# A change to a kernel

A Trainium2 kernel in raw Bass. Each change is traced through the code before it is run; then its result is given, and at the end why.

## The inputs

From the reference program:

~~~python
D_MODEL = 1024
BATCH = 1
SEQ = 128
DEPTH = 1
DEC_BATCH = 1
DEC_SEQ = 1024
PAST_LEN = 128
GRID_W = 64
POOL_GROUPS = 4
POOL_GROUP_DIM = D_MODEL // 8
POOL_DIM = POOL_GROUPS * POOL_GROUP_DIM
POOL_WINDOWS = (2, 4, 8, 16)
DN_HEADS = 8
DN_HEAD_DIM = D_MODEL // DN_HEADS
DN_DIM = DN_HEADS * DN_HEAD_DIM
CONV_K = 5
CHUNK = 64
N_BRANCH = 2
N_EXPERTS = 16
EXPERT_DIM = D_MODEL
EC_FACTOR = 2
EPS = 1e-6
OFF_POOL = 0
OFF_Q = OFF_POOL + POOL_DIM
OFF_K = OFF_Q + DN_DIM
OFF_V = OFF_K + DN_DIM
OFF_G = OFF_V + DN_DIM
OFF_BETA = OFF_G + DN_DIM
OFF_ALPHA = OFF_BETA + 2 * DN_HEADS
OFF_MERGE = OFF_ALPHA + 2 * DN_HEADS
IN_COLS = OFF_MERGE + N_BRANCH * D_MODEL
kernel_name = "hybrid_pool_deltanet_ec_diffusion_step"
_drawn_inputs = setup_inputs
def setup_inputs(seed: int = 0) -> dict:
    key = jax.random.key(seed)
    ks = jax.random.split(key, 26)
    f32 = jnp.float32
    def nrm(k, shape, scale):
        return jax.random.normal(k, shape, f32) * scale
    st_shape = (DEC_BATCH, DEPTH, DN_HEADS, DN_HEAD_DIM, DN_HEAD_DIM)
    a_log = jnp.log(jax.random.uniform(ks[10], (DEPTH, 2, DN_HEADS), f32, 1.0, 16.0))
    dt = jax.random.uniform(ks[11], (DEPTH, 2, DN_HEADS), f32, 1e-3, 1e-1)
    dt_bias = dt + jnp.log(-jnp.expm1(-dt))
    return {
        "x_prompt": nrm(ks[0], (BATCH, SEQ, D_MODEL), 1.0),
        "x_sample": nrm(ks[1], (DEC_BATCH, DEC_SEQ, D_MODEL), 1.0),
        "state_dn_fwd": nrm(ks[2], st_shape, 0.5),
        "state_dn_bwd": nrm(ks[3], st_shape, 0.5),
        "c": nrm(ks[4], (DEC_BATCH, D_MODEL), 1.0),
        "c_ctx": nrm(ks[5], (D_MODEL,), 1.0),
        "ada_w": nrm(ks[6], (DEPTH, D_MODEL, 6 * D_MODEL), 0.02),
        "ada_b": nrm(ks[7], (DEPTH, 6 * D_MODEL), 0.02),
        "norm1_g": 1.0 + nrm(ks[8], (DEPTH, D_MODEL), 0.05),
        "norm2_g": 1.0 + nrm(ks[9], (DEPTH, D_MODEL), 0.05),
        "w_in": nrm(ks[12], (DEPTH, D_MODEL, IN_COLS), D_MODEL ** -0.5),
        "pool_w": nrm(ks[13], (DEPTH, POOL_GROUPS, POOL_GROUP_DIM, POOL_GROUP_DIM), POOL_GROUP_DIM ** -0.5),
        "pool_scale": 1.0 + nrm(ks[14], (DEPTH, POOL_DIM), 0.1),
        "pool_proj": nrm(ks[15], (DEPTH, POOL_DIM, D_MODEL), POOL_DIM ** -0.5),
        "dn_conv": nrm(ks[16], (DEPTH, CONV_K, 3 * DN_DIM), CONV_K ** -0.5),
        "dn_a_log": a_log,
        "dn_dt_bias": dt_bias,
        "dn_onorm_g": 1.0 + nrm(ks[17], (DEPTH, DN_HEAD_DIM), 0.05),
        "dn_proj": nrm(ks[18], (DEPTH, DN_DIM, D_MODEL), DN_DIM ** -0.5),
        "w_out": nrm(ks[19], (DEPTH, D_MODEL, D_MODEL), D_MODEL ** -0.5),
        "router_w": nrm(ks[20], (DEPTH, D_MODEL, N_EXPERTS), D_MODEL ** -0.5),
        "exp_w_gate": nrm(ks[21], (DEPTH, N_EXPERTS, D_MODEL, EXPERT_DIM), D_MODEL ** -0.5),
        "exp_w_up": nrm(ks[22], (DEPTH, N_EXPERTS, D_MODEL, EXPERT_DIM), D_MODEL ** -0.5),
        "exp_w_down": nrm(ks[23], (DEPTH, N_EXPERTS, EXPERT_DIM, D_MODEL), EXPERT_DIM ** -0.5),
        "final_norm_g": 1.0 + nrm(ks[24], (D_MODEL,), 0.05),
    }
def setup_inputs(seed=0):
    import zlib
    import numpy as np
    out = dict(_drawn_inputs(seed))
    spreads = {}
    factors = {'state_dn_fwd': 6.441,
     'state_dn_bwd': 5.19,
     'norm2_g': 3.198,
     'pool_scale': 2.74,
     'dn_onorm_g': 7.294}
    for name, (base, spread) in spreads.items():
        noise = np.random.default_rng([zlib.crc32(name.encode()), seed]).standard_normal(out[name].shape)
        drawn = base * np.exp(spread * noise) if base else spread * noise
        out[name] = jnp.asarray(drawn.astype(out[name].dtype))
    for name, factor in factors.items():
        out[name] = (out[name] * factor).astype(out[name].dtype)
    return out
~~~

## The kernel

This version passes the check below. Parts that the changes do not touch are left out, as marked.

~~~python
from contextlib import ExitStack
import numpy as np
import concourse.bass as bass
from concourse import mybir
ALU = mybir.AluOpType
ACT = mybir.ActivationFunctionType
F32 = mybir.dt.float32
F16 = mybir.dt.float16
U32 = mybir.dt.uint32
AX_X = mybir.AxisListType.X
P = 128
D = 1024
KD = D // P
CTX, LAT = 128, 1024
T = CTX + LAT
NT = T // P
H = 8
# ... lines 18 to 23 left out
E = 16
CAP_L, CAP_C = 2 * LAT // E, 2 * CTX // E
CAP = CAP_L + CAP_C
NQ = 4
QD = D // NQ
QROWS = NQ * CAP_C
EPS = 1e-6
OFF_POOL = 0
# ... lines 32 to 37 left out
OFF_MERGE = OFF_ALPHA + 2 * H
# ... lines 39 to 41 left out
SIDE_LOOP = 2 * (H - 1)
PW = CTX + LAT + 4 * PAD
CW = PW - 2 * PAD
LAT0 = CTX + 2 * PAD
LN_EXP = "natural_log_exp_and_others"
ROW_ADA_B, ROW_NORM1, ROW_PSCALE, ROW_ONORM, ROW_CCTX, ROW_C = 0, 48, 56, 60, 61, 69
# ... lines 48 to 57 stand in the diff
def build(nc, a, out_p, out_s, out_sf, out_sb, dbg=None, stop=99):
    ctx = ExitStack()
    with ctx:
        sems = {}
        def sem(name):
            if name not in sems:
                sems[name] = ctx.enter_context(nc.semaphore(name))
            return sems[name]
        def reach(step):
            return sem(next(f"{e}_once" for e, steps in ONCE.items() if step in steps)), 1
        def at_step(step):
            e = next(e for e, steps in ONCE.items() if step in steps)
            return sem(f"{e}_once"), ONCE[e].index(step) + 1
        dve_steps = [0]
        WORDS = (nc.sbuf_usable_end - nc.sbuf_base) // 4 - 64
        arena = ctx.enter_context(nc.sbuf_tensor("arena", [P, WORDS], F32))
        banks = [ctx.enter_context(nc.psum_tensor(f"bank{i}", [P, 512], F32)) for i in range(8)]
        at_word = [0]
        def take(n):
            o = at_word[0]
            at_word[0] += n
            assert at_word[0] <= WORDS, (at_word[0], WORDS)
            return arena[:, o:o + n]
        mod_dram = nc.dram_tensor("mod_dram", (2, 6 * D), F32).ap()
        b_dram = nc.dram_tensor("b_dram", (H * P, T), F32).ap()
        g_dram = nc.dram_tensor("g_dram", (2 * H, T), F32).ap()
        h2_dram = nc.dram_tensor("h2_dram", (T, D), F32).ap()
        x2_dram = nc.dram_tensor("x2_dram", (T, D), F32).ap()
        side_dram = nc.dram_tensor("side_dram", (SIDE * P, T), F32).ap()
        ident, ones, tri_f, tri_b = (take(P) for _ in range(4))
# ... lines 88 to 99 left out
        PERSIST = at_word[0]
        hT = take(KD * T)
        hT3 = hT.rearrange("p (k t) -> p k t", k=KD)
        BT_AT = at_word[0]
# ... lines 104 to 106 left out
        at_word[0] = BT_AT
        x_all = take(NT * D).rearrange("p (t d) -> p t d", t=NT)
        at_word[0] = HEADS_AT
        ada_slot = [take(KD * D).rearrange("p (k n) -> p k n", k=KD) for _ in range(2)]
        rows_in = take(P)
# ... lines 112 to 176 left out
        def modulate_x(act):
            act.wait_ge(*at_step("modT_ready"))
            for j, (c, k, half_) in enumerate(H_USES):
                act.wait_ge(sem("xT_filled"), j + 1)
                n, at = (CTX, 0) if c == 0 else (512, CTX + 512 * half_)
# ... lines 182 to 205 left out
            nc.tensor.transpose(banks[0][:, 128:128 + CONV_ROWS], convr_in[0:CONV_ROWS, :], ident[0:CONV_ROWS, 0:CONV_ROWS]).then_inc(*reach("cols_T"))
# ... lines 207 to 210 left out
            nc.tensor.transpose(banks[0][:, 256:288], mod_r1[0:32, :], ident[0:32, 0:32]).then_inc(*reach("mod1_T"))
# ... lines 212 to 235 left out
            nc.tensor.transpose(banks[0][:, 0:2 * KD], mod_r2[0:2 * KD, :], ident[0:2 * KD, 0:2 * KD]).then_inc(*reach("mod2_T"))
# ... lines 237 to 259 left out
        def dve1(dve):
            n = dve_steps
            def step(ins):
                n[0] += 1
                ins.then_inc(sem("dve_step"), 1)
                dve.wait_ge(sem("dve_step"), n[0])
# ... lines 266 to 323 left out
        at_word[0] = BT_AT
# ... lines 325 to 329 left out
        half = lambda: v3(take(T // 2).bitcast(F16))
        grow = [take(T) for _ in range(2)]
# ... lines 332 to 341 left out
        S = [[take(P) for _ in range(2)] for _ in range(2)]
# ... lines 343 to 346 left out
        HEADS_END = at_word[0]
        at_word[0] = BT_AT + ATTN_AT
        bT3 = take(KD * T).rearrange("p (k t) -> p k t", k=KD)
        at_word[0] = BT_AT
# ... lines 351 to 380 left out
        SPAN = ((0, CTX), (CTX, 512), (CTX + 512, 512))
# ... lines 382 to 395 left out
        def project(pe, h, order, name, k):
            span = int(name[1])
            at, n = SPAN[span]
            place = order.index(name) + 1 if order is FIRST else unit_at(h, name)
            if k == 0:
                if span == 0:
                    if name[0] in MAT:
                        pe.wait_ge(sem(f"w_in{MAT[name[0]]}"), 16 if order is FIRST else 16 * (h + 2))
                    else:
                        x = "ABCDEF".index(name[0])
                        pe.wait_ge(sem(f"w_side_in{x % 2}"), 16 * (h + 1 + x // 2))
                if not (order is FIRST and place <= 2):
                    pe.wait_ge(sem("pj_drained"), place - 2)
            w = w_head[MAT[name[0]]] if name[0] in MAT else w_side["ABCDEF".index(name[0]) % 2]
            ins = nc.tensor.matmul(unit_bank(order, name)[:, 0:n], w[:, k, :], hT3[:, k, at:at + n], start=(k == 0), stop=(k == KD - 1))
            if k == KD - 1:
                ins.then_inc(sem("pj_filled"), 1)
# ... lines 413 to 419 left out
        def evac_unit(act, h, order, name, place=None):
            span = int(name[1])
            at, n = SPAN[span]
# ... lines 423 to 430 left out
            else:
# ... lines 432 to 434 left out
                dst = side[x % 2][:, at:at + n]
            nc.scalar.activation(dst, bank[:, 0:n], ACT.Copy).then_inc(sem("pj_drained"), 1)
        def load_side(sp, tile):
            col = OFF_MERGE + tile * P if not (isinstance(tile, int) and tile >= 2 * KD) else OFF_POOL + (tile - 2 * KD) * P
            par = tile % 2 if isinstance(tile, int) else None
            sp.dma_start(w_side[par], a["w_in"][0].rearrange("(k p) n -> p k n", p=P)[:, :, col:col + P]).then_inc(sem(f"w_side_in{par}"), 16)
        def load_side_loop(sp, h, x):
            sp.dma_start(w_side[x], a["w_in"][0].rearrange("(k p) n -> p k n", p=P)[:, :, bass.ds(OFF_MERGE + (2 * h + x) * P, P)]).then_inc(sem(f"w_side_in{x}"), 16)
        def store_side(sp, h, name, tile, x):
            sp.wait_ge(sem("pj_drained"), unit_at(h, name))
            rows = side_dram[tile * P:(tile + 1) * P, :] if isinstance(tile, int) else side_dram[bass.ds(tile * P, P), :]
            sp.dma_start(rows, side[x]).then_inc(sem(f"side_out{x}"), 16)
        def load_w(sp, h, j):
            off = (OFF_Q, OFF_K, OFF_V, OFF_G)[j]
# ... lines 449 to 456 stand in the diff
                sp.dma_start((out_sf, out_sb)[d].rearrange("b l h k v -> (b l h k) v")[bass.ds(h * P, P), :], S[d][0]).then_inc(sem(f"S_out{d}"), 16)
        def store_b(sp, h):
            sp.wait_ge(sem("b_ready"), h + 1)
            sp.dma_start(b_dram[bass.ds(h * P, P), :], kq_flat[1]).then_inc(sem("b_out"), 16)
        def sync4(sp):
# ... lines 462 to 502 left out
        def body_pe(pe, h, last_h=False):
# ... lines 504 to 521 left out
            for d, name in enumerate(("kk", "kq")):
                if d == 1:
                    pe.wait_ge(sem("q_normed"), h + 1)
                for g in range(3):
                    drained(pe, h, d, name, g)
                    for i in range(3):
                        at = tcol(3 * g + i)
# ... lines 529 to 579 left out
            scan_fills = [(t, i) for t in range(NT) for i in range(3)]
            scan_fills = [scan_fills[j * len(scan_fills) // n_fills] for j in range(n_fills)]
            for t in range(NT):
                for d in range(2):
                    s, ti = S[d][min(t, 1)], tile_at(d, t)
# ... lines 585 to 591 stand in the diff
                    pe.wait_ge(sem(f"R_ready{d}"), h * NT + t + 1)
                    nc.tensor.matmul(TRI[d][1][:, 0:P], Yf[d][:, tile_at(d, t), :], scan[:, 0, d, :], start=True, stop=True).then_inc(sem(f"vn_filled{d}"), 1)
                fill(scan_fills.count((t, 1)))
                for d in range(2):
                    s, ti = S[d][min(t, 1)], tile_at(d, t)
# ... lines 597 to 600 left out
                    nc.tensor.matmul(TRI[d][2][:, 0:P], grow[d][:, ti * P:(ti + 1) * P], s, start=True, stop=False)
# ... lines 602 to 605 left out
            for g in range(3):
                for i in range(3):
                    last = nc.tensor.transpose(TRI[0][g][:, i * P:(i + 1) * P], kq[0][:, 3 * g + i, :], ident)
# ... lines 609 to 611 left out
        def body_act(act, h, last_h=False):
# ... lines 613 to 615 left out
            def silu(j):
# ... lines 617 to 626 left out
                else:
# ... lines 628 to 630 left out
                    nc.scalar.activation(dm_flat[j][:, CTX:T], qkvg[j][:, LAT0:LAT0 + LAT], ACT.Square).then_inc(sem("sq_ready"), 1)
# ... lines 632 to 641 left out
            for d in range(2):
                for b, (at, n) in enumerate(SPAN):
                    filled(act, h, d, ("nq", "nk")[d], b)
                    nc.scalar.activation(dm_flat[d][:, at:at + n], TRI[d][b][:, 0:n], ACT.Ln, bias=eps_c).then_inc(sem(f"drained{d}_act"), 1)
# ... lines 646 to 677 left out
            for lv, b in enumerate(LEVELS):
# ... lines 679 to 681 left out
                done = (("B2",), ("C0",), ("C1",), (), ("C2",), ()) if last_h else (("A2",), (), ("v1",), ("v2",), (), ("B1",))
# ... lines 683 to 702 left out
            nc.scalar.activation(orow, orow, ACT.Exp, scale=-0.5).then_inc(sem("o_rstd"), 1)
        def conv_tap(dve, h, j, tap):
# ... lines 705 to 708 left out
            w = conv_w[:, bass.ds(tap * 3 * H + j * H + h, 1)]
            if tap == 0:
                ins = nc.vector.tensor_scalar(qkvg[j][:, 0:CW], raw[j][:, 0:CW], w, None, ALU.mult)
            else:
                ins = nc.vector.scalar_tensor_tensor(qkvg[j][:, 0:CW], raw[j][:, tap:tap + CW], w, qkvg[j][:, 0:CW], ALU.mult, ALU.add)
            ins.then_inc(sem("tap_done" if tap < TAPS - 1 else "conv_done"), 1)
        def body_dve(dve, h, last_h=False):
            for tap in range(TAPS):
                conv_tap(dve, h, 1, tap)
            for d, name in ((1, "k_normed"), (0, "q_normed")):
                dve.wait_ge(sem("rnorm"), 2 * h + 2 - d)
                nc.vector.tensor_tensor(qkvg[d][:, 0:CTX], qkvg[d][:, 0:CTX], dm_flat[d][:, 0:CTX], ALU.mult)
                nc.vector.tensor_tensor(qkvg[d][:, LAT0:LAT0 + LAT], qkvg[d][:, LAT0:LAT0 + LAT], dm_flat[d][:, CTX:T], ALU.mult).then_inc(sem(name), 1)
            for g in range(3):
# ... lines 723 to 729 stand in the diff
                                                   tab["gc"][:, t, bass.ds(h + d * H, 1)], 0.0, ALU.subtract, ALU.min)
                last.then_inc(sem("gdiff"), 1)
            for d in range(2):
                dve.wait_ge(sem("decay_masked"), 2 * h + d + 1)
                all_drained(dve, h, 0, "kk")
                for g in range(3):
                    nc.vector.tensor_tensor(Yf[d][:, 3 * g:3 * g + 3, :], kq[0][:, 3 * g:3 * g + 3, :], dm[d][:, 3 * g:3 * g + 3, :], ALU.mult).then_inc(sem("lt_ready"), 1)
            for d in range(2):
                nc.vector.tensor_copy(Xs[d], ident_h.unsqueeze(1).to_broadcast([P, NT, P])).then_inc(sem("X_eye"), 1)
            for d in range(2):
                for g in range(3):
                    filled(dve, h, d, "LT", g)
                    nc.vector.tensor_tensor(Yf[d][:, 3 * g:3 * g + 3, :], TRI[d][g][:, 0:384].rearrange("p (t c) -> p t c", t=3),
                                            tab["nbeta"][:, 3 * g:3 * g + 3, bass.ds(h + d * H, 1)].to_broadcast([P, 3, P]), ALU.mult).then_inc(sem(f"drained{d}_dve"), 1)
            for d in range(2):
                dve.wait_ge(sem("grow_exp"), 2 * h + d + 1)
                nc.vector.tensor_tensor(grow[d][:, 0:CTX], qT[:, 0:CTX], grow[d][:, 0:CTX], ALU.mult)
                nc.vector.tensor_tensor(grow[d][:, CTX:T], qT[:, LAT0:LAT0 + LAT], grow[d][:, CTX:T], ALU.mult).then_inc(sem("qd_ready"), 1)
            dve.wait_ge(sem("X_eye"), 2 * h + 2)
            for d in range(2):
                for g in range(3):
                    dve.wait_ge(sem("nL_ready"), 6 * h + 3 * d + g + 1)
                    alone(dve)
                    nc.vector.copy_predicated(Xs[d][:, 3 * g:3 * g + 3, :], masks[:, d, 0, :].unsqueeze(1).to_broadcast([P, 3, P]), nL[d][:, 3 * g:3 * g + 3, :]).then_inc(sem("X_init"), 1)
# ... lines 754 to 766 left out
            for d in range(2):
                for g in range(3):
                    filled(dve, h, d, "fix", g)
                    nc.vector.tensor_tensor(flat(Yf[d], g), TRI[d][g][:, 0:384], flat(Ys[d], g), ALU.add).then_inc(sem(f"drained{d}_dve"), 1)
            for d in range(2):
                dve.wait_ge(sem("vb_ready"), 2 * h + d + 1)
            for t in range(NT):
                for d in range(2):
                    ti = tile_at(d, t)
                    dve.wait_ge(sem(f"kS_filled{d}"), h * NT + t + 1)
                    nc.vector.scalar_tensor_tensor(scan[:, 0, d, :], TRI[d][0][:, 0:P], tab["nbeg"][:, ti, bass.ds(h + d * H, 1)],
                                                   vb[d][:, ti, :], ALU.mult, ALU.add).then_inc(sem(f"R_ready{d}"), 1)
                if not last_h:
                    conv_tap(dve, h + 1, 2 * (t // TAPS), t % TAPS)
                for d in range(2):
# ... lines 782 to 784 left out
                    nc.vector.scalar_tensor_tensor(s, s, tab["dl"][:, ti, bass.ds(h + d * H, 1)], TRI[d][0][:, 0:P], ALU.mult, ALU.add).then_inc(sem(f"S_upd{d}"), 1)
# ... lines 786 to 794 left out
            for g in range(3):
# ... lines 796 to 799 left out
                else:
                    at = tcol(3 * g)
# ... lines 802 to 859 left out
        def _(sp):
# ... lines 861 to 866 left out
        def _(pe):
# ... lines 868 to 876 left out
        def _(act):
# ... lines 878 to 885 left out
        def _(dve):
# ... lines 887 to 898 left out
        def _(pool):
# ... lines 900 to 903 left out
def later(nc, a, v, out_p, out_s, dbg, stop):
    dve_steps = v["dve_steps"]
    alone, reach, at_step = v["alone"], v["reach"], v["at_step"]
    sem, take, at_word, banks, arena = v["sem"], v["take"], v["at_word"], v["banks"], v["arena"]
    ident, cols, modT3, small, eps_c = v["ident"], v["cols"], v["modT3"], v["small"], v["eps_c"]
    hT3 = v["hT3"]
    bT3, w_dn = v["bT3"], v["w_dn"]
    HEADS_END, BT_AT, PERSIST = v["HEADS_END"], v["BT_AT"], v["PERSIST"]
    mod_dram, h2_dram, x2_dram, side_dram = v["mod_dram"], v["h2_dram"], v["x2_dram"], v["side_dram"]
    COLS = ((0, CTX), (CTX, 512), (CTX + 512, 512))
    OPEN_AT = BT_AT + 2 * KD * 512
    BT_FROM = BT_AT + v["ATTN_AT"]
    BACK_AT = BT_FROM + KD * T
    at_word[0] = PERSIST
    mixT = take(KD * T)
    mixT3 = mixT.rearrange("p (k t) -> p k t", k=KD)
    assert at_word[0] <= BT_AT
    at_word[0] = OPEN_AT
# ... lines 922 to 930 left out
    at_word[0] = OPEN_AT
    w_outs = take(KD * D).rearrange("p (k n) -> p k n", k=KD)
    assert at_word[0] <= BT_FROM
    NL = 4
    at_word[0] = BACK_AT
# ... lines 936 to 939 left out
    router = take(KD * E).rearrange("p (k e) -> p k e", k=KD)
    assert BACK_AT + 4 * T <= HEADS_END - 2 * T - 2 * KD * P - 4 * P
    at_word[0] = BT_AT
    w_pp = take(NG * D).rearrange("p (g n) -> p g n", g=NG)
    NTC = 3
    CH = T // NTC
# ... lines 946 to 983 left out
    def pe5(pe):
        pe.wait_ge(sem("b_ready"), H)
        pe.wait_ge(sem("b_in"), 16)
        for n in range(MIX_UNITS):
            dt, c = n // NTC, n % NTC
            half, col = dt // 4, (dt % 4) * P
# ... lines 990 to 1032 left out
        for b, (at, n) in enumerate(COLS):
# ... lines 1034 to 1044 left out
    def dve5(dve):
        n = dve_steps
        def step(ins):
            n[0] += 1
            ins.then_inc(sem("dve_step"), 1)
            dve.wait_ge(sem("dve_step"), n[0])
# ... lines 1051 to 1081 left out
        def means(g):
# ... lines 1083 to 1097 left out
            nc.vector.tensor_tensor(mean, mean, u, ALU.subtract).then_inc(sem("pool_in_ready"), 1)
# ... lines 1099 to 1105 left out
        nc.vector.memset(ctxbuf[0], 0.0).then_inc(*reach("halo_zero"))
# ... lines 1107 to 1115 left out
    def dve6(dve):
        def mix_a(n):
# ... lines 1118 to 1122 left out
            nc.vector.tensor_tensor(g_, g_, banks[n % RING][:, 0:CH], ALU.mult).then_inc(sem("mix_prod"), 1)
        def mix_sum(n):
            dt, c = (n - MIX_UNITS) // NTC, n % NTC
            dve.wait_ge(sem("mix_prod"), n - MIX_UNITS + 1)
            at = dt * T + c * CH
            nc.vector.tensor_tensor(mixT[:, at:at + CH], mixT[:, at:at + CH], sg[dt % NL][:, c * CH:(c + 1) * CH], ALU.add).then_inc(sem("mix_drained"), 1)
        for n in range(MIX_UNITS, 2 * MIX_UNITS):
            mix_a(n)
# ... lines 1131 to 1136 stand in the diff
    XR = 2
    x_t = [take(D) for _ in range(XR)]
    assert at_word[0] <= BACK_AT
    at_word[0] = BACK_AT
    h2_t = [take(D) for _ in range(XR)]
    prod = [take(D) for _ in range(XR)]
    h2T = [take(D).rearrange("p (k t) -> p k t", k=KD) for _ in range(XR)]
    assert at_word[0] <= BACK_AT + 2 * NG * T
    st7 = small[:, 5:8]
    ssum = [small[:, 8 + i:9 + i] for i in range(2)]
    rstd = [small[:, 10 + i:11 + i] for i in range(2)]
    lnb = [small[:, 12 + i:13 + i] for i in range(2)]
# ... lines 1149 to 1196 stand in the diff
            act.wait_ge(sem("x1_ready"), t + 1)
            nc.scalar.activation(prod[t % XR], x_t[t % XR], ACT.Square, accum_out=ssum[t % 2]).then_inc(sem("act7"), 1)
            act.wait_ge(sem("act7"), 2 * t + 1)
# ... lines 1200 to 1295 stand in the diff
    w_unit = [take(KD * HALF).rearrange("p (k n) -> p k n", k=KD) for _ in range(NU)]
    xs_l, xs_c = take(D), take(QD)
    xsT = take(KD * CAP).rearrange("p (k c) -> p k c", k=KD)
    hid = take(KD * CAP).rearrange("p (k c) -> p k c", k=KD)
    sil = [take(CAP) for _ in range(2)]
    ysT = take(KD * CAP_L).rearrange("p (k c) -> p k c", k=KD)
    ys_l, ys_c = take(D), take(QD)
    NJ = QD // P
    xsT_c = xsT[:, :, CAP_L:CAP].rearrange("p (q j) c -> p q j c", q=NQ)
    ysT_c = take(KD * CAP_C).rearrange("p (j r) -> p j r", j=NJ)
    WMATS = ((0, 0), (1, 0), (0, 1), (1, 1), (2, 0), (2, 1))
    def load_unit(sp, e, u_):
        m, half = WMATS[u_]
        src = a[("exp_w_gate", "exp_w_up", "exp_w_down")[m]][0].rearrange("e k n -> (e k) n")[bass.ds(e * D, D), half * HALF:(half + 1) * HALF]
        sp.dma_start(w_unit[u_], src.rearrange("(k p) n -> p k n", p=P)).then_inc(sem(f"unit_in{u_}"), 16)
    def sync9(sp):
        sp.wait_ge(sem("logits_filled"), NT)
        for s in range(XR):
            n_s = len(range(s, NT, XR))
            sp.wait_ge(sem(f"x1_out{s}"), 16 * n_s)
            sp.wait_ge(sem(f"h2_out{s}"), 16 * n_s)
        for u_ in range(NU):
            load_unit(sp, 0, u_)
        with sp.Fori(0, E - 1) as e:
            for name, units in (("gu_filled", (0, 1, 2, 3)), ("dn_filled", (4, 5))):
                for u_ in units:
                    half = WMATS[u_][1]
                    sp.wait_ge(sem(name), e * KD + (half + 1) * (KD // 2))
                    load_unit(sp, e + 1, u_)
    def gather(pool, e):
        pool.wait_ge(sem("gather_idx"), e + 1)
        alone(pool)
        nc.gpsimd.indirect_dma_start(xs_l, None, h2_dram, bass.IndirectOffsetOnAxis(ap=idx_now[0][:, 0:1], axis=0)).then_inc(sem("xs_in"), 16)
        nc.gpsimd.indirect_dma_start(xs_c[0:QROWS, :], None, h2_quarters, bass.IndirectOffsetOnAxis(ap=idx_now[0][0:QROWS, 1:2], axis=0)).then_inc(sem("xs_in"), 16)
    def scatter(pool, e):
        pool.wait_ge(sem("ys_ready"), e + 1)
        alone(pool)
        nc.gpsimd.indirect_dma_start(x2_dram, bass.IndirectOffsetOnAxis(ap=idx_now[1][:, 0:1], axis=0), ys_l, None, compute_op=ALU.add).then_inc(sem("scattered"), 16)
        nc.gpsimd.indirect_dma_start(x2_quarters, bass.IndirectOffsetOnAxis(ap=idx_now[1][0:QROWS, 1:2], axis=0), ys_c[0:QROWS, :], None, compute_op=ALU.add).then_inc(sem("scattered"), 16)
# ... lines 1335 to 1337 left out
    def pool9(pool):
        for s in range(XR):
            n_s = len(range(s, NT, XR))
            pool.wait_ge(sem(f"x1_out{s}"), 16 * n_s)
            pool.wait_ge(sem(f"h2_out{s}"), 16 * n_s)
# ... lines 1343 to 1350 left out
    def turn_in(pe, e, first=False):
# ... lines 1352 to 1368 left out
    def body9_pe(pe, e, first=False, last_e=False):
        pe.wait_ge(sem("xsT_ready"), e + 1)
        for f in range(KD):
            half, col = f // 4, (f % 4) * P
# ... lines 1373 to 1384 left out
        for dt in range(KD):
            half, col = dt // 4, (dt % 4) * P
# ... lines 1387 to 1396 left out
        body9_pe(pe, 0, first=True)
# ... lines 1398 to 1432 left out
        for half in range(2):
# ... lines 1434 to 1436 left out
    def body9_dve(dve, e, first=False, last_e=False):
# ... lines 1438 to 1450 left out
        body9_dve(dve, 0, first=True)
# ... lines 1452 to 1455 left out
    at_word[0] = ROUTE_END
# ... lines 1457 to 1461 left out
    def sync10(sp):
        sp.wait_ge(sem("scattered"), 32 * E)
        sp.dma_start(fin_row, a["final_norm_g"].rearrange("(o d) -> o d", o=1).to_broadcast([P, D])).then_inc(sem("fin_in"), 16)
        for t in range(NT):
            if t >= 3:
                sp.wait_ge(sem("yf_ready"), t - 2)
            sp.dma_start(xf[t % 3], x2_dram[t * P:(t + 1) * P, :]).then_inc(sem(f"xf_in{t % 3}"), 16)
# ... lines 1469 to 1480 left out
    def act10(act):
        act.preload_act_table_set(LN_EXP)
        for t in range(NT):
# ... lines 1484 to 1488 left out
            nc.scalar.activation(frs[:, t:t + 1], fln[:, t:t + 1], ACT.Exp, scale=-0.5).then_inc(sem("frs_ready"), 1)
    def dve10(dve):
        dve.wait_ge(sem("fin_in"), 16)
        for t in range(NT):
# ... lines 1493 to 1495 left out
            nc.vector.scalar_tensor_tensor(yf[t % 3], xf[t % 3], frs[:, t:t + 1], fin_row, ALU.mult, ALU.mult).then_inc(sem("yf_ready"), 1)
# ... lines 1497 to 1513 left out
        if stop >= 9:
            pe9(pe)
    def f_act(act):
        if stop >= 5:
            act5(act)
# ... lines 1519 to 1526 stand in the diff
    def f_dve(dve):
        if stop >= 5:
            dve5(dve)
        if stop >= 6:
            dve6(dve)
            dve7(dve)
        if stop >= 8:
            dve8(dve)
# ... lines 1535 to 1541 left out
_INS = ["x_prompt", "x_sample", "state_dn_fwd", "state_dn_bwd", "c", "c_ctx", "ada_w", "ada_b", "norm1_g",
        "norm2_g", "w_in", "pool_w", "pool_scale", "pool_proj", "dn_conv", "dn_a_log", "dn_dt_bias",
        "dn_onorm_g", "dn_proj", "w_out", "router_w", "exp_w_gate", "exp_w_up", "exp_w_down", "final_norm_g"]
_OUTS = [(1, CTX, D), (1, LAT, D), (1, 1, H, P, P), (1, 1, H, P, P)]
# ... lines 1546 to 1575 left out
~~~

## The check

Each version is built for the chip and then run in the instruction-level simulator with its race detector on. The run must end, and the outputs must be finite and agree with the reference within bounds. A version can fail by a data race, a semaphore race, a deadlock, NaN or inf, wrong values, a read of memory that it has not written, or a refusal by the build. The simulator fills memory that was never written with NaN and refuses most reads of bytes that still belong to an earlier tile.

## Change 1, to the kernel above

~~~diff
--- before.py
+++ after.py
@@ -48,10 +48,10 @@
 N_ROWS = 77
 CONV_ROWS = TAPS * 3 * H
 ONCE = {
-    "pe": ["cols_T", "mod1_T", "bd_filled", "bd_T", "gsum_filled", "gT_filled", "mod2_T", "affT_filled", "topkT_filled"],
-    "act": ["silu_c_ready", "x_std", "sig_exp", "softplus_ln", "g_exp", "route_exp"],
+    "pe": ["cols_T", "mod1_T", "bd_filled", "bd_T", "gsum_filled", "gT_filled", "mod2_T", "topkT_filled"],
+    "act": ["silu_c_ready", "x_std", "sig_exp", "softplus_ln", "g_exp"],
     "dve": ["cols_ready", "x_rstd", "modT_ready", "bdT_ready", "absz", "g_ready", "gc_ready",
-            "gT_ready", "gate2_ready", "halo_zero", "amp2_ready", "route_shift", "aff_ready", "topk_ready", "routes_ready"],
+            "gT_ready", "gate2_ready", "halo_zero", "amp2_ready", "topk_ready", "routes_ready"],
 }
 def tcol(t):
     return 0 if t == 0 else LAT0 + (t - 1) * P
@@ -449,8 +449,8 @@
             sp.dma_start(w_head[j], a["w_in"][0].rearrange("(k p) n -> p k n", p=P)[:, :, bass.ds(off + h * P, P)]).then_inc(sem(f"w_in{j}"), 16)
         def load_decay_and_state(sp, h):
             for d in range(2):
-                sp.dma_start(grow[d], g_dram[bass.ds(h + d * H, 1), :].to_broadcast([P, T])).then_inc(sem(f"grow_in{d}"), 16)
-                sp.dma_start(S[d][1], (a["state_dn_fwd"], a["state_dn_bwd"])[d].rearrange("b l h k v -> (b l h k) v")[bass.ds(h * P, P), :]).then_inc(sem(f"S_in{d}"), 16)
+                sp.dma_start(grow[d], g_dram[bass.ds(h + d * H, 1), :].to_broadcast([P, T])).then_inc(sem(f"head_in{d}"), 16)
+                sp.dma_start(S[d][1], (a["state_dn_fwd"], a["state_dn_bwd"])[d].rearrange("b l h k v -> (b l h k) v")[bass.ds(h * P, P), :]).then_inc(sem(f"head_in{d}"), 16)
         def store_states(sp, h):
             for d in range(2):
                 sp.wait_ge(sem(f"S_upd{d}"), h * (NT + 1) + 2)
@@ -585,7 +585,7 @@
                     at = tcol(ti)
                     pe.wait_ge(sem(f"S_upd{d}"), h * (NT + 1) + t + 1)
                     if t == 1:
-                        pe.wait_ge(sem(f"S_in{d}"), 16 * h + 16)
+                        pe.wait_ge(sem(f"head_in{d}"), 32 * h + 32)
                     nc.tensor.matmul(TRI[d][0][:, 0:P], kT[:, at:at + P], s, start=True, stop=True).then_inc(sem(f"kS_filled{d}"), 1)
                 fill(scan_fills.count((t, 0)))
                 for d in range(2):
@@ -723,7 +723,7 @@
                 filled(dve, h, 1, "vT", g)
                 nc.vector.tensor_copy(flat(vtok, g), TRI[1][g][:, 0:384]).then_inc(sem("drained1_dve"), 1)
             for d in range(2):
-                dve.wait_ge(sem(f"grow_in{d}"), 16 * h + 16)
+                dve.wait_ge(sem(f"head_in{d}"), 32 * h + 32)
                 dve.wait_ge(sem("q_normed" if d == 0 else "k_normed"), h + 1)
                 for t in range(NT):
                     last = nc.vector.tensor_scalar(dm_flat[d][:, t * P:(t + 1) * P], grow[d][:, t * P:(t + 1) * P],
@@ -1131,6 +1131,24 @@
             if n > MIX_UNITS:
                 mix_sum(n - 1)
         mix_sum(2 * MIX_UNITS - 1)
+    at_word[0] = BT_AT
+    routing = {n: take(NT * E) for n in ("logit", "aff")}
+    mx, sm = take(NT), take(NT)
+    affT = take(T)
+    vals3 = [take(CAP_L), take(CAP_L), take(CAP_C)]
+    idxu3 = [take(CAP_L).bitcast(U32), take(CAP_L).bitcast(U32), take(CAP_C).bitcast(U32)]
+    idxf3 = [take(CAP_L), take(CAP_L), take(CAP_C)]
+    turned_v, turned_i = (take(CAP_L).rearrange("p (r j) -> p r j", j=8) for _ in range(2))
+    AFF_BANK = (banks[7][:, 0:512], banks[7][:, 0:512], banks[6][:, 256:384])
+    gates_l, gates_c, idx_l, idx_c = take(E), take(E), take(E).bitcast(U32), take(E).bitcast(U32)
+    vals_q, idx_q = take(NQ * CAP_C), take(NQ * CAP_C)
+    h2_quarters = h2_dram.rearrange("t (q c) -> (t q) c", q=NQ)
+    x2_quarters = x2_dram.rearrange("t (q c) -> (t q) c", q=NQ)
+    idx_now = [take(4).bitcast(U32) for _ in range(2)]
+    ROUTE_AT, ROUTE_END = BT_AT, at_word[0]
+    assert ROUTE_END <= OPEN_AT
+    lg3 = routing["logit"].rearrange("p (t e) -> p t e", t=NT)
+    af3 = routing["aff"].rearrange("p (t e) -> p t e", t=NT)
     at_word[0] = BT_FROM
     row = {n: [take(D) for _ in range(2)] for n in ("gate1", "amp2", "shift2")}
     norm2_row = take(D)
@@ -1149,48 +1167,74 @@
     def x_tile(t):
         return a["x_prompt"][0] if t == 0 else a["x_sample"][0, (t - 1) * P:t * P, :]
     MIX_ALL = 2 * MIX_UNITS
+    TILE = tuple(range(1, NT)) + (0,)
+    ROWS_ALL = 16 * 8
+    AHEAD = 5
+    NL2 = NT // 2
+    GROUPS = (range(0, NL2), range(NL2, 2 * NL2), range(2 * NL2, NT))
+    GROUP_AT = (0, NL2 * P, 2 * NL2 * P)
     def sync7(sp):
         sp.wait_ge(sem("br_filled"), MIX_UNITS)
         for c in range(2):
             for i, n in ((2, "gate1"), (4, "amp2"), (3, "shift2")):
                 sp.dma_start(row[n][c], mod_dram[c:c + 1, i * D:(i + 1) * D].to_broadcast([P, D])).then_inc(sem("rows_in"), 16)
         sp.dma_start(norm2_row, a["norm2_g"].to_broadcast([P, D])).then_inc(sem("rows_in"), 16)
-        sp.dma_start(router, a["router_w"][0].rearrange("(k p) e -> p k e", p=P)).then_inc(sem("router_in"), 16)
-        for t in range(XR):
-            sp.dma_start(x_t[t % XR], x_tile(t)).then_inc(sem(f"xt_in{t % XR}"), 16)
-        for t in range(NT):
-            sp.wait_ge(sem("x1_ready"), t + 1)
-            sp.dma_start(x2_dram[t * P:(t + 1) * P, :], x_t[t % XR]).then_inc(sem(f"x1_out{t % XR}"), 16)
-            sp.wait_ge(sem("h2_ready"), t + 1)
-            sp.dma_start(h2_dram[t * P:(t + 1) * P, :], h2_t[t % XR]).then_inc(sem(f"h2_out{t % XR}"), 16)
-            if t + XR < NT:
-                sp.wait_ge(sem(f"x1_out{t % XR}"), 16 * (t // XR + 1))
-                sp.dma_start(x_t[t % XR], x_tile(t + XR)).then_inc(sem(f"xt_in{t % XR}"), 16)
+        sp.dma_start(router, a["router_w"][0].rearrange("(k p) e -> p k e", p=P)).then_inc(sem("rows_in"), 16)
+        for i in range(XR):
+            sp.dma_start(x_t[i % XR], x_tile(TILE[i])).then_inc(sem(f"xt_in{i % XR}"), 16)
+        for i in range(NT):
+            t = TILE[i]
+            sp.wait_ge(sem("x1_ready"), i + 1)
+            sp.dma_start(x2_dram[t * P:(t + 1) * P, :], x_t[i % XR]).then_inc(sem(f"x1_out{i % XR}"), 16)
+            sp.wait_ge(sem("h2_ready"), i + 1)
+            sp.dma_start(h2_dram[t * P:(t + 1) * P, :], h2_t[i % XR]).then_inc(sem(f"h2_out{i % XR}"), 16)
+            if i + XR < NT:
+                sp.wait_ge(sem(f"x1_out{i % XR}"), 16 * (i // XR + 1))
+                sp.dma_start(x_t[i % XR], x_tile(TILE[i + XR])).then_inc(sem(f"xt_in{i % XR}"), 16)
     def pe7(pe):
         pe.wait_ge(sem("w_out_in"), 16)
         pe.wait_ge(sem("mix_drained"), MIX_ALL)
-        def project(t):
-            if t >= 2:
-                pe.wait_ge(sem("y_drained"), t - 1)
-            for half in range(2):
-                for k in range(KD):
-                    last = nc.tensor.matmul(banks[2 * (t % 2) + half][:, 0:512], mixT3[:, k, t * P:(t + 1) * P], w_outs[:, k, half * 512:(half + 1) * 512], start=(k == 0), stop=(k == KD - 1))
-            last.then_inc(sem("y_filled"), 1)
-        project(0)
-        pe.wait_ge(sem("router_in"), 16)
-        for t in range(NT):
-            if t + 1 < NT:
-                project(t + 1)
-            pe.wait_ge(sem("h2_ready"), t + 1)
-            if t > 0:
-                pe.wait_ge(sem("h2T_ready"), t)
+        def project(i, half):
+            t = TILE[i]
+            if i >= 2 and half == 0:
+                pe.wait_ge(sem("y_drained"), i - 1)
             for k in range(KD):
-                last = nc.tensor.transpose(banks[4 + k // 4][:, (k % 4) * P:(k % 4 + 1) * P], h2_t[t % XR][:, k * P:(k + 1) * P], ident)
+                last = nc.tensor.matmul(banks[2 * (i % 2) + half][:, 0:512], mixT3[:, k, t * P:(t + 1) * P], w_outs[:, k, half * 512:(half + 1) * 512], start=(k == 0), stop=(k == KD - 1))
+            if half == 1:
+                last.then_inc(sem("y_filled"), 1)
+        def turn_affinities(g):
+            pe.wait_ge(sem("aff_ready"), g + 1)
+            for n, i in enumerate(GROUPS[g]):
+                last = nc.tensor.transpose(AFF_BANK[g][0:E, n * P:(n + 1) * P], af3[:, i, :], ident)
+            last.then_inc(sem("affT_filled"), 1)
+        def last_latent():
+            return 2 * NL2 - 1
+        project(0, 0)
+        project(0, 1)
+        pe.wait_ge(sem("rows_in"), 16 * 8)
+        def turn_h2(i):
+            pe.wait_ge(sem("h2_ready"), i + 1)
+            if i > 0:
+                pe.wait_ge(sem("h2T_ready"), i)
+            for k in range(KD):
+                last = nc.tensor.transpose(banks[4 + k // 4][:, (k % 4) * P:(k % 4 + 1) * P], h2_t[i % XR][:, k * P:(k + 1) * P], ident)
             last.then_inc(sem("h2T_filled"), 1)
-            pe.wait_ge(sem("h2T_ready"), t + 1)
+            pe.wait_ge(sem("h2T_ready"), i + 1)
             for k in range(KD):
-                last = nc.tensor.matmul(banks[6][:, t * E:(t + 1) * E], h2T[t % XR][:, k, :], router[:, k, :], start=(k == 0), stop=(k == KD - 1))
+                last = nc.tensor.matmul(banks[6][:, i * E:(i + 1) * E], h2T[i % XR][:, k, :], router[:, k, :], start=(k == 0), stop=(k == KD - 1))
             last.then_inc(sem("logits_filled"), 1)
+        for i in range(NT):
+            if i + 1 < NT:
+                project(i + 1, 0)
+                if i == NL2:
+                    turn_affinities(0)
+                if i != last_latent():
+                    project(i + 1, 1)
+            turn_h2(i)
+            if i == last_latent():
+                project(i + 1, 1)
+                turn_affinities(1)
+        turn_affinities(2)
     def act7(act):
         act.preload_act_table_set(LN_EXP)
         for t in range(NT):
@@ -1200,96 +1244,132 @@
             nc.scalar.activation(lnb[t % 2], ssum[t % 2], ACT.Ln, scale=1.0 / D, bias=eps_c).then_inc(sem("act7"), 1)
             act.wait_ge(sem("act7"), 2 * t + 2)
             nc.scalar.activation(rstd[t % 2], lnb[t % 2], ACT.Exp, scale=-0.5).then_inc(sem("rstd2"), 1)
+            if t == NL2:
+                routes_exp(act, 0)
             act.wait_ge(sem("h2T_filled"), t + 1)
             for i in range(2):
                 last = nc.scalar.activation(h2T[t % XR][:, 4 * i:4 * i + 4, :].rearrange("p k t -> p (k t)"), banks[4 + i][:, 0:512], ACT.Copy)
             last.then_inc(sem("h2T_ready"), 1)
+        routes_exp(act, 1)
+        routes_exp(act, 2)
+    def routes_exp(act, g):
+        act.wait_ge(sem("route_shift"), g + 1)
+        nc.scalar.activation(af3[:, GROUPS[g][0]:GROUPS[g][-1] + 1, :], lg3[:, GROUPS[g][0]:GROUPS[g][-1] + 1, :], ACT.Exp).then_inc(sem("route_exp"), 1)
     def dve7(dve):
-        dve.wait_ge(sem("rows_in"), 16 * 7)
-        for c in range(2):
-            last = nc.vector.scalar_tensor_tensor(row["amp2"][c], row["amp2"][c], 1.0, norm2_row, ALU.add, ALU.mult)
-        last.then_inc(*reach("amp2_ready"))
-        dve.wait_ge(*at_step("amp2_ready"))
-        for t in range(NT):
-            c, s = min(t, 1), t % XR
-            dve.wait_ge(sem("y_filled"), t + 1)
-            if t >= 2:
-                dve.wait_ge(sem("rstd2"), t - 1)
-            for half in range(2):
-                last = nc.vector.tensor_tensor(prod[s][:, half * 512:(half + 1) * 512], banks[2 * (t % 2) + half][:, 0:512], row["gate1"][c][:, half * 512:(half + 1) * 512], ALU.mult)
-            last.then_inc(sem("y_drained"), 1)
-            dve.wait_ge(sem("y_drained"), t + 1)
-            dve.wait_ge(sem(f"xt_in{s}"), 16 * (t // XR + 1))
-            nc.vector.tensor_tensor(x_t[s], x_t[s], prod[s], ALU.add).then_inc(sem("x1_ready"), 1)
-            dve.wait_ge(sem("rstd2"), t + 1)
-            if t >= XR:
-                dve.wait_ge(sem(f"h2_out{s}"), 16 * (t // XR))
-                dve.wait_ge(sem("h2T_filled"), t - 1)
-            nc.vector.scalar_tensor_tensor(h2_t[s], x_t[s], rstd[t % 2], row["amp2"][c], ALU.mult, ALU.mult).then_inc(sem("h2_scaled"), 1)
-            dve.wait_ge(sem("h2_scaled"), t + 1)
-            nc.vector.tensor_tensor(h2_t[s], h2_t[s], row["shift2"][c], ALU.add).then_inc(sem("h2_ready"), 1)
-    at_word[0] = PERSIST
-    routing = {n: take(NT * E) for n in ("logit", "aff")}
-    mx, sm = take(NT), take(NT)
-    affT = take(T)
-    work = take(T)
-    vals, idxu, idxf = take(CAP), take(CAP).bitcast(U32), take(CAP)
-    gates_l, gates_c, idx_l, idx_c = take(E), take(E), take(E).bitcast(U32), take(E).bitcast(U32)
-    vals_q, idx_q = take(NQ * CAP_C), take(NQ * CAP_C)
-    h2_quarters = h2_dram.rearrange("t (q c) -> (t q) c", q=NQ)
-    x2_quarters = x2_dram.rearrange("t (q c) -> (t q) c", q=NQ)
-    idx_now = [take(4).bitcast(U32) for _ in range(2)]
-    ROUTE_END = at_word[0]
-    lg3 = routing["logit"].rearrange("p (t e) -> p t e", t=NT)
-    af3 = routing["aff"].rearrange("p (t e) -> p t e", t=NT)
-    def dve8(dve):
         n = dve_steps
         def step(ins):
             n[0] += 1
             ins.then_inc(sem("dve_step"), 1)
             dve.wait_ge(sem("dve_step"), n[0])
-        dve.wait_ge(sem("logits_filled"), NT)
-        lps = banks[6][:, 0:NT * E].rearrange("p (t e) -> p t e", t=NT)
-        step(nc.vector.tensor_reduce(mx, lps, AX_X, ALU.max))
-        nc.vector.tensor_tensor(lg3, lps, mx.unsqueeze(2).to_broadcast([P, NT, E]), ALU.subtract).then_inc(*reach("route_shift"))
-        dve.wait_ge(*at_step("route_exp"))
-        step(nc.vector.tensor_reduce(sm, af3, AX_X, ALU.add))
-        step(nc.vector.reciprocal(sm, sm))
-        nc.vector.tensor_tensor(af3, af3, sm.unsqueeze(2).to_broadcast([P, NT, E]), ALU.mult).then_inc(*reach("aff_ready"))
-        dve.wait_ge(*at_step("affT_filled"))
-        for b in range(3):
-            last = nc.vector.tensor_copy(affT[0:E, b * 384:(b + 1) * 384], banks[b][0:E, 0:384])
+        dve.wait_ge(sem("rows_in"), ROWS_ALL)
+        for c in range(2):
+            last = nc.vector.scalar_tensor_tensor(row["amp2"][c], row["amp2"][c], 1.0, norm2_row, ALU.add, ALU.mult)
+        last.then_inc(*reach("amp2_ready"))
+        dve.wait_ge(*at_step("amp2_ready"))
+        def residual(i):
+            c, s = min(TILE[i], 1), i % XR
+            dve.wait_ge(sem("y_filled"), i + 1)
+            if i >= 2:
+                dve.wait_ge(sem("rstd2"), i - 1)
+            for half in range(2):
+                last = nc.vector.tensor_tensor(prod[s][:, half * 512:(half + 1) * 512], banks[2 * (i % 2) + half][:, 0:512], row["gate1"][c][:, half * 512:(half + 1) * 512], ALU.mult)
+            last.then_inc(sem("y_drained"), 1)
+            dve.wait_ge(sem("y_drained"), i + 1)
+            dve.wait_ge(sem(f"xt_in{s}"), 16 * (i // XR + 1))
+            nc.vector.tensor_tensor(x_t[s], x_t[s], prod[s], ALU.add).then_inc(sem("x1_ready"), 1)
+        def normed(i):
+            c, s = min(TILE[i], 1), i % XR
+            dve.wait_ge(sem("rstd2"), i + 1)
+            if i >= XR:
+                dve.wait_ge(sem(f"h2_out{s}"), 16 * (i // XR))
+                dve.wait_ge(sem("h2T_filled"), i - 1)
+            nc.vector.scalar_tensor_tensor(h2_t[s], x_t[s], rstd[i % 2], row["amp2"][c], ALU.mult, ALU.mult).then_inc(sem("h2_scaled"), 1)
+            dve.wait_ge(sem("h2_scaled"), i + 1)
+            nc.vector.tensor_tensor(h2_t[s], h2_t[s], row["shift2"][c], ALU.add).then_inc(sem("h2_ready"), 1)
+        def shift_logits(g):
+            at, to = GROUPS[g][0], GROUPS[g][-1] + 1
+            dve.wait_ge(sem("logits_filled"), to)
+            lps = banks[6][:, 0:NT * E].rearrange("p (t e) -> p t e", t=NT)[:, at:to, :]
+            step(nc.vector.tensor_reduce(mx[:, at:to], lps, AX_X, ALU.max))
+            nc.vector.tensor_tensor(lg3[:, at:to, :], lps, mx[:, at:to].unsqueeze(2).to_broadcast([P, to - at, E]), ALU.subtract).then_inc(sem("route_shift"), 1)
+        def affinities(g):
+            at, to = GROUPS[g][0], GROUPS[g][-1] + 1
+            dve.wait_ge(sem("route_exp"), g + 1)
+            step(nc.vector.tensor_reduce(sm[:, at:to], af3[:, at:to, :], AX_X, ALU.add))
+            step(nc.vector.reciprocal(sm[:, at:to], sm[:, at:to]))
+            nc.vector.tensor_tensor(af3[:, at:to, :], af3[:, at:to, :], sm[:, at:to].unsqueeze(2).to_broadcast([P, to - at, E]), ALU.mult).then_inc(sem("aff_ready"), 1)
+        def take_affinities(g):
+            dve.wait_ge(sem("affT_filled"), g + 1)
+            n_tok = len(GROUPS[g]) * P
+            step(nc.vector.tensor_copy(affT[0:E, GROUP_AT[g]:GROUP_AT[g] + n_tok], AFF_BANK[g][0:E, 0:n_tok]))
+        def top_round(g, r):
+            row_ = affT[0:E, GROUP_AT[g]:GROUP_AT[g] + len(GROUPS[g]) * P]
+            cap = CAP_C if g == 2 else CAP_L
+            o = CAP_L - 8 * (r + 1) if g == 1 else 8 * r
+            step(nc.vector.max(vals3[g][0:E, o:o + 8], row_))
+            step(nc.vector.max_index(idxu3[g][0:E, o:o + 8], vals3[g][0:E, o:o + 8], row_))
+            if r < cap // 8 - 1:
+                step(nc.vector.match_replace(row_, vals3[g][0:E, o:o + 8], row_, -1.0))
+        rounds = CAP_L // 8
+        done = 0
+        for i in range(NT):
+            residual(i)
+            if i == NL2:
+                shift_logits(0)
+            normed(i)
+            if i == NL2:
+                affinities(0)
+            if i == NL2 + 1:
+                take_affinities(0)
+            if NL2 + 1 <= i < 2 * NL2 - 1:
+                for r in range(done, min(done + AHEAD, rounds)):
+                    top_round(0, r)
+                done = min(done + AHEAD, rounds)
+            if i == 2 * NL2 - 1:
+                for r in range(done, rounds):
+                    top_round(0, r)
+                step(nc.vector.tensor_copy(idxf3[0][0:E, :], idxu3[0][0:E, :]))
+                shift_logits(1)
+                affinities(1)
+        take_affinities(1)
+        shift_logits(2)
+        affinities(2)
+        for r in range(rounds):
+            top_round(1, r)
+        take_affinities(2)
+        for r in range(CAP_C // 8):
+            top_round(2, r)
+        step(nc.vector.tensor_copy(idxf3[1][0:E, :], idxu3[1][0:E, :]))
+        step(nc.vector.tensor_copy(idxf3[2][0:E, :], idxu3[2][0:E, :]))
+        for j in range(8):
+            nc.vector.tensor_copy(turned_v[0:E, :, 7 - j], vals3[1][0:E, :].rearrange("p (r j) -> p r j", j=8)[:, :, j])
+            last = nc.vector.tensor_copy(turned_i[0:E, :, 7 - j], idxf3[1][0:E, :].rearrange("p (r j) -> p r j", j=8)[:, :, j])
         step(last)
-        for at, n_tok, cap, col in ((CTX, LAT, CAP_L, 0), (0, CTX, CAP_C, CAP_L)):
-            row_ = affT[0:E, at:at + n_tok]
-            for r in range(cap // 8):
-                o = col + 8 * r
-                step(nc.vector.max(vals[0:E, o:o + 8], row_))
-                step(nc.vector.max_index(idxu[0:E, o:o + 8], vals[0:E, o:o + 8], row_))
-                if r < cap // 8 - 1:
-                    step(nc.vector.match_replace(row_, vals[0:E, o:o + 8], row_, -1.0))
-        step(nc.vector.tensor_copy(idxf[0:E, :], idxu[0:E, :]))
+        first = idxf3[1]
+        tv, ti_ = (x.rearrange("p r j -> p (r j)") for x in (turned_v, turned_i))
+        step(nc.vector.tensor_tensor(first[0:E, :], vals3[0][0:E, :], tv[0:E, :], ALU.is_ge))
+        step(nc.vector.tensor_scalar(ti_[0:E, :], ti_[0:E, :], float(NL2 * P), None, ALU.add))
+        step(nc.vector.tensor_tensor(idxf3[0][0:E, :], idxf3[0][0:E, :], ti_[0:E, :], ALU.subtract))
+        step(nc.vector.tensor_tensor(idxf3[0][0:E, :], idxf3[0][0:E, :], first[0:E, :], ALU.mult))
+        step(nc.vector.tensor_tensor(idxf3[0][0:E, :], idxf3[0][0:E, :], ti_[0:E, :], ALU.add))
+        nc.vector.tensor_scalar(idxf3[0][0:E, :], idxf3[0][0:E, :], float(CTX), None, ALU.add)
+        nc.vector.tensor_tensor(vals3[0][0:E, :], vals3[0][0:E, :], tv[0:E, :], ALU.max)
         for q in range(NQ):
-            nc.vector.tensor_copy(vals_q[0:E, q * CAP_C:(q + 1) * CAP_C], vals[0:E, CAP_L:CAP])
-            nc.vector.tensor_scalar(idx_q[0:E, q * CAP_C:(q + 1) * CAP_C], idxf[0:E, CAP_L:CAP], float(NQ), float(q), ALU.mult, ALU.add)
-        nc.vector.tensor_scalar(idxf[0:E, 0:CAP_L], idxf[0:E, 0:CAP_L], float(CTX), None, ALU.add).then_inc(*reach("topk_ready"))
+            nc.vector.tensor_copy(vals_q[0:E, q * CAP_C:(q + 1) * CAP_C], vals3[2][0:E, :])
+            last = nc.vector.tensor_scalar(idx_q[0:E, q * CAP_C:(q + 1) * CAP_C], idxf3[2][0:E, :], float(NQ), float(q), ALU.mult, ALU.add)
+        last.then_inc(*reach("topk_ready"))
+    at_word[0] = ROUTE_END
+    def dve8(dve):
         dve.wait_ge(*at_step("topkT_filled"))
         nc.vector.tensor_copy(gates_l, banks[3][:, 0:E])
         nc.vector.tensor_copy(gates_c[0:QROWS, :], banks[3][0:QROWS, E:2 * E])
         nc.vector.tensor_copy(idx_l, banks[3][:, 2 * E:3 * E])
         nc.vector.tensor_copy(idx_c[0:QROWS, :], banks[3][0:QROWS, 3 * E:4 * E]).then_inc(*reach("routes_ready"))
-    def act8(act):
-        act.wait_ge(*at_step("route_shift"))
-        nc.scalar.activation(routing["aff"], routing["logit"], ACT.Exp).then_inc(*reach("route_exp"))
     def pe8(pe):
-        pe.wait_ge(*at_step("aff_ready"))
-        for t in range(NT):
-            last = nc.tensor.transpose(banks[t // 3][0:E, (t % 3) * P:(t % 3 + 1) * P], af3[:, t, :], ident)
-        last.then_inc(*reach("affT_filled"))
         pe.wait_ge(*at_step("topk_ready"))
-        nc.tensor.transpose(banks[3][:, 0:E], vals[0:E, 0:CAP_L], ident[0:E, 0:E])
+        nc.tensor.transpose(banks[3][:, 0:E], vals3[0][0:E, :], ident[0:E, 0:E])
         nc.tensor.transpose(banks[3][0:QROWS, E:2 * E], vals_q[0:E, :], ident[0:E, 0:E])
-        nc.tensor.transpose(banks[3][:, 2 * E:3 * E], idxf[0:E, 0:CAP_L], ident[0:E, 0:E])
+        nc.tensor.transpose(banks[3][:, 2 * E:3 * E], idxf3[0][0:E, :], ident[0:E, 0:E])
         nc.tensor.transpose(banks[3][0:QROWS, 3 * E:4 * E], idx_q[0:E, :], ident[0:E, 0:E]).then_inc(*reach("topkT_filled"))
     NU = 6
     HALF = D // 2
@@ -1519,8 +1599,6 @@
         if stop >= 6:
             act6(act)
             act7(act)
-        if stop >= 8:
-            act8(act)
         if stop >= 9:
             act9(act)
             act10(act)
~~~

### Trace

1. The hunks, in order.
- ONCE: drops "affT_filled", "route_exp", "route_shift" and "aff_ready". The `pe_once`, `act_once` and `dve_once` targets shift.
- `load_decay_and_state`, the PE scan and the DVE decay table: `grow_in{d}` and `S_in{d}` become `head_in{d}`, waited at 32h+32.
- Routing buffers move from PERSIST to BT_AT. The new ones are `vals3`, `idxu3`, `idxf3`, `turned_v`, `turned_i` and `AFF_BANK` (banks 7, 7 and 6).
- `sync7`: tile order becomes `TILE`, and the router load joins `rows_in`.
- `pe7`: `project` is split by half, and `turn_affinities` is interleaved.
- `act7`: gains `routes_exp`. `act8` is removed.
- `dve7`: gains shift, affinities and top-k by group. `dve8` shrinks, and `pe8` keeps only its last transposes.

2. ONCE order. For DVE, the remaining late steps are "amp2_ready" (start of `dve7`), "topk_ready" (end of `dve7`) and "routes_ready" (`dve8`), the same order as the list. PE keeps "topkT_filled" last. The removed names become plain semaphores: `route_shift`, `route_exp`, `aff_ready` and `affT_filled`. Their printed producers and waiters all use the new form.

3. `head_in{d}`. Each head adds 16 for grow and 16 for S. Head 0 waits for 32, head 1 for 64 and head 7 for 256. Can a partial count satisfy a wait? The value 32h+32 is the full sum of everything issued through head h, so it needs both DMAs unless head h+1's load is already in flight. DVE must pass its wait before it computes with grow, and PE must pass its wait before scan step 1. The place where `load_decay_and_state` is called for the next head is among the left-out lines. The printed lines show no count that is wrong.

4. `rows_in`. Two values of c times three rows gives 6, plus `norm2_row` and `router` makes 8, or 128. `ROWS_ALL = 16 * 8` and the PE wait of `16 * 8` both equal 128. Both demand the full total, so no partial completion passes. This closes.

5. Space. With NT=9, E=16, CAP_L=128 and CAP_C=16, the routing takes are 288+18+1152+272+272+272+256+64+128+8 = 2730 words. OPEN_AT − BT_AT is 2·8·512 = 8192, so `assert ROUTE_END <= OPEN_AT` holds. `w_unit` now starts at BT_AT+2730. The expert total cannot be formed, since PERSIST's takes are left out.
Could routing overwrite `w_pp` (4096 words at BT_AT) too early? The first routing write in `dve7` waits for `logits_filled` 4. That comes after PE's own earlier branch matmuls, and the Trainium skill's page on TensorE says matmuls complete in program order. Ordered.

6. Groups. NL2=4, so GROUPS are 0..3, 4..7 and 8. TILE is (1,...,8,0). GROUP_AT is 0, 512, 1024.

7. First group, by hand.
- DVE i=4: `residual(4)` raises `x1_ready` to 5. `shift_logits(0)` waits `logits_filled` 4 and raises `route_shift` to 1. `normed(4)` waits `rstd2` 5. `affinities(0)` waits `route_exp` 1.
- ACT t=4: waits `x1_ready` 5, raises `rstd2` to 5, then `routes_exp(act, 0)` waits `route_shift` 1 and raises `route_exp` to 1.
- PE i=4: `project(5, 0)`, then `turn_affinities(0)` waits `aff_ready` 1, then `project(5, 1)` raises `y_filled` to 6, which DVE's `residual(5)` needs.

No link waits on a later one here. Does `shift_logits(0)` read bank 6 while PE writes it? PE's next write to bank 6 is in `turn_h2(4)`, behind `h2_ready` 5. DVE raises that after its bank 6 reads, and its queue is strict FIFO. No collision.

8. Middle trips, DVE i=5 and 6. `take_affinities(0)` reads bank 7 after `affT_filled` 1. Then `range(done, min(done + AHEAD, rounds))` runs rounds 0..4 and 5..9 of 16. Each `step` waits on its own instruction. At i=7 rounds 10..15 finish the group. The slices o=8r end at 128, inside `vals3[0]`.

9. Second group. DVE at i=7 runs, inside the loop under `if i == 2 * NL2 - 1:`, `shift_logits(1)` then `affinities(1)`.
- `shift_logits(1)` waits `logits_filled` 8. PE i=7 runs `project(8, 0)`, skips `project(8, 1)` because i equals `last_latent()`, and runs `turn_h2(7)`, which needs `h2_ready` 8. `normed(7)` has already given it. ACT t=7 gives `h2T_ready` 8. So `logits_filled` reaches 8, and `route_shift` becomes 2.
- `affinities(1)` executes `dve.wait_ge(sem("route_exp"), g + 1)`, that is 2.

Who raises `route_exp` to 2? Only `routes_exp(act, 1)`.

10. Where does ACT reach `routes_exp(act, 1)`? In `act7` the loop is `for t in range(NT):`. Only `if t == NL2: routes_exp(act, 0)` stands inside it; `routes_exp(act, 1)` and `routes_exp(act, 2)` stand after the loop. After t=7 ACT enters t=8 and meets `act.wait_ge(sem("x1_ready"), t + 1)`, which needs 9.
`x1_ready` is raised once per `residual(i)`, so 9 needs `residual(8)`. That call opens DVE's i=8 iteration, after `affinities(1)` of i=7.

11. Is there another way round the cycle? DVE sits at `route_exp` ≥ 2 with the value 1. ACT sits at `x1_ready` ≥ 9 with the value 8. PE finishes `turn_h2(7)` and `project(8, 1)`, then stops in `turn_affinities(1)` at `aff_ready` ≥ 2, which DVE has yet to give. The sync queue waits in its i=8 trip for `x1_ready` 9. None of these increments comes from a DMA or another queue. Each engine's stream is sequential, so the hold does not depend on timing.

12. Remaining places, briefly. For g=2, bank 6 columns 256:384 lie beyond logits 0:144, and `turn_affinities(2)` follows all logits. The reversed merge (largest of list 0 against smallest of list 1) uses `o = CAP_L - 8 * (r + 1)` with `7 - j`, which gives a full reversal. Indices get 512 for the second half and then CTX. All of this would run only after the stall.

13. Weighing. The possible concerns are the unseen caller of `load_decay_and_state` and the unformed expert space total; no printed line shows either one failing. The certain fault is the ACT and DVE cycle at i=7 and t=8: `route_exp` 2 needs ACT past t=8, which needs `x1_ready` 9, which needs DVE past `route_exp` 2. It holds on every schedule, and nothing in the printed code before it fails. The forecast is a deadlock in the middle of phase 7.

Verdict before the run: it deadlocks (chance of passing: 3 in 100).

### Result

The version deadlocked.

~~~text
DeadlockException: Deadlock detected!
simulate(): machine quiescent with 24 timeline(s) still parked — deadlock:
  core 0 I-374: parked on SemWait { wait: SyncWait { sync_type: semaphore, id: 154, ant_name: Some("x1_ready"), wait_mode: sem_ge_imm, wait_value: Some(9), wait_reg: None }, receive_overhead_ns: 0 }
  core 0 I-3893: parked on SemWait { wait: SyncWait { sync_type: semaphore, id: 212, ant_name: Some("aff_ready"), wait_mode: sem_ge_imm, wait_value: Some(2), wait_reg: None }, receive_overhead_ns: 29 }
  core 0 I-5975: parked on SemWait { wait: SyncWait { sync_type: semaphore, id: 154, ant_name: Some("x1_ready"), wait_mode: sem_ge_imm, wait_value: Some(9), wait_reg: None }, receive_overhead_ns: 8 }
[cut]
~~~

## Trying a fix

Steps 9 to 11 found this. The two `x1_ready` 9 waits are those of `act7` and `sync7`, and `aff_ready` 2 is that of `turn_affinities(1)`. The expected `route_exp` 2 wait of DVE is not in the lines printed before the cut.

~~~diff
--- before.py
+++ after.py
@@ -1251,5 +1251,6 @@
                 last = nc.scalar.activation(h2T[t % XR][:, 4 * i:4 * i + 4, :].rearrange("p k t -> p (k t)"), banks[4 + i][:, 0:512], ACT.Copy)
             last.then_inc(sem("h2T_ready"), 1)
-        routes_exp(act, 1)
+            if t == 2 * NL2 - 1:
+                routes_exp(act, 1)
         routes_exp(act, 2)
     def routes_exp(act, g):
~~~

ACT now runs `routes_exp(act, 1)` at t=7, after raising `h2T_ready` to 8. PE can therefore raise `logits_filled` to 8, DVE `route_shift` to 2 and ACT `route_exp` to 2, before anything needs `x1_ready` 9. `project(8, 1)` precedes `turn_affinities(1)`, so `residual(8)` gets `y_filled` 9. Group 2 follows the last logits. No semaphore total or space changes. The remaining risk is a fault hidden behind the stall, in the merge or the expert buffers' new place. Chance of passing: 88 in 100.

The patched version passed the check.

The run confirms that the patch cures the cycle and that the later code passes; the patched version was not run on a chip. No overlap is given up, since `residual(8)` follows `affinities(1)` anyway. The forecast's "before anything needs `x1_ready` 9" is false: `sync7` may already wait there, harmlessly. Another place is after `rstd2` at t=8, with DVE's `affinities(1)` moved behind `residual(8)`.

## Why change 1 failed

The rule is that an engine issues its stream in sequence and stays at an unmet wait. It comes from the code read with the Trainium skill's page "Debugging Trainium Hangs", which lists unsatisfiable semaphore waits as a cause.

Before the change, `act8` held the routing's Exp behind all of `act7`, and `dve8` asked for it only after `dve7` had ended. A chip would hang too (not run).

The trace in hindsight. The forecast was right. Step 1 is false in one detail that decides nothing: the `pe_once` and `dve_once` targets of remaining steps shift, but no `act_once` target does, because "route_exp" was the last entry of its list. Steps 9 and 10 decided it, and step 11 closed the cycle and also named the parked PE wait. The routing sum recounts to 2730 words against 8192. Step 3 left the caller of `load_decay_and_state` open, and step 5 rested on left-out lines for the earlier matmuls and for the expert total. The patched version keeps both places unchanged, so the check found no fault there. Step 12's reversed merge is likewise settled for these inputs.

To carry over. When one engine's work is moved into a trip of a pipelined loop, find the trip in which each partner engine supplies the awaited increment, and check that the partner need not first pass a wait that only work behind the first engine's own wait can satisfy.
